# A change to a kernel

A Trainium2 kernel in Tile. Each change is traced through the code before it is run; then its result is given, and at the end why.

## The inputs

From the reference program:

~~~python
D_MODEL = 2048
BATCH = 1
SEQ = 256
DEPTH = 1
CHUNK = 64
MEM_LEN = 256
D_MIX = D_MODEL
D_POOL = D_MIX // 2
POOL_WINDOWS = (2, 4, 8, 16)
N_POOL_GROUPS = len(POOL_WINDOWS)
POOL_GROUP = D_POOL // N_POOL_GROUPS
D_GLA = D_MIX - D_POOL
GLA_HEADS = 4
GLA_DV = D_GLA // GLA_HEADS
GLA_DK = GLA_DV // 2
D_GLA_K = GLA_HEADS * GLA_DK
GLA_GATE_RANK = 16
GLA_GATE_TEMP = 16.0
XATTN_HEADS = 4
XATTN_HEAD_DIM = D_MODEL // XATTN_HEADS
D_FF = ((8 * D_MODEL // 3 + 255) // 256) * 256
RMS_EPS = 1e-6
IN_SPLITS = (D_POOL,
             D_POOL + D_GLA_K,
             D_POOL + 2 * D_GLA_K,
             D_POOL + 2 * D_GLA_K + D_GLA,
             D_POOL + 2 * D_GLA_K + 2 * D_GLA)
IN_COLS = D_POOL + 2 * D_GLA_K + 2 * D_GLA + GLA_GATE_RANK
kernel_name = "hymba_pool_gla_macaron_memxattn"
_drawn_inputs = setup_inputs
def setup_inputs(seed: int = 0) -> dict:
    key = jax.random.key(seed)
    ks = jax.random.split(key, 32)
    def dense(k, shape, fan_in):
        return jax.random.normal(k, shape, jnp.float32) * (fan_in ** -0.5)
    def gain(k, shape):
        return 1.0 + 0.02 * jax.random.normal(k, shape, jnp.float32)
    L = DEPTH
    return {
        "x": jax.random.normal(ks[0], (BATCH, SEQ, D_MODEL), jnp.float32),
        "mem": jax.random.normal(ks[1], (BATCH, MEM_LEN, D_MODEL), jnp.float32),
        "ffn1_norm": gain(ks[2], (L, D_MODEL)),
        "ffn1_w_gate": dense(ks[3], (L, D_MODEL, D_FF), D_MODEL),
        "ffn1_w_up": dense(ks[4], (L, D_MODEL, D_FF), D_MODEL),
        "ffn1_w_down": dense(ks[5], (L, D_FF, D_MODEL), D_FF),
        "mix_norm": gain(ks[6], (L, D_MODEL)),
        "w_in": dense(ks[7], (L, D_MODEL, IN_COLS), D_MODEL),
        "pool_w": dense(ks[8], (L, N_POOL_GROUPS, POOL_GROUP, POOL_GROUP), POOL_GROUP),
        "pool_scale": 1.0 + 0.1 * jax.random.normal(ks[9], (L, D_POOL), jnp.float32),
        "gla_w_a2": dense(ks[10], (L, GLA_GATE_RANK, D_GLA_K), GLA_GATE_RANK),
        "gla_b_a": 0.1 * jax.random.normal(ks[11], (L, D_GLA_K), jnp.float32),
        "gla_head_norm": gain(ks[12], (L, D_GLA)),
        "w_out": dense(ks[13], (L, D_MIX, D_MODEL), D_MIX),
        "xattn_norm": gain(ks[14], (L, D_MODEL)),
        "mem_norm": gain(ks[15], (L, D_MODEL)),
        "xattn_w_q": dense(ks[16], (L, D_MODEL, D_MODEL), D_MODEL),
        "xattn_w_kv": dense(ks[17], (L, D_MODEL, 2 * D_MODEL), D_MODEL),
        "xattn_w_o": dense(ks[18], (L, D_MODEL, D_MODEL), D_MODEL),
        "ffn2_norm": gain(ks[19], (L, D_MODEL)),
        "ffn2_w_gate": dense(ks[20], (L, D_MODEL, D_FF), D_MODEL),
        "ffn2_w_up": dense(ks[21], (L, D_MODEL, D_FF), D_MODEL),
        "ffn2_w_down": dense(ks[22], (L, D_FF, D_MODEL), D_FF),
        "final_norm": gain(ks[23], (D_MODEL,)),
    }
def setup_inputs(seed=0):
    import zlib
    import numpy as np
    out = dict(_drawn_inputs(seed))
    spreads = {}
    factors = {'ffn1_norm': 5.649,
     'mix_norm': 3.272,
     'gla_b_a': 3.692,
     'gla_head_norm': 8.0,
     'xattn_norm': 8.0,
     'mem_norm': 8.0,
     'ffn2_norm': 21.445,
     'final_norm': 8.263}
    for name, (base, spread) in spreads.items():
        noise = np.random.default_rng([zlib.crc32(name.encode()), seed]).standard_normal(out[name].shape)
        drawn = base * np.exp(spread * noise) if base else spread * noise
        out[name] = __import__('jax').numpy.asarray(drawn.astype(out[name].dtype))
    for name, factor in factors.items():
        out[name] = (out[name] * factor).astype(out[name].dtype)
    return out
~~~

## The kernel

This version passes the check below. Parts that the changes do not touch are left out, as marked.

~~~python
from contextlib import ExitStack
import concourse.bass as bass
import concourse.tile as tile
from concourse import mybir
from concourse.masks import make_identity
F32 = mybir.dt.float32
F32R = mybir.dt.float32r
AF = mybir.ActivationFunctionType
ALU = mybir.AluOpType
AX = mybir.AxisListType
PSUM = bass.MemoryType.PSUM
P = 128
D = 2048
S = 256
M = 256
FF = 5632
KT = D // P
NB = 512
CH = 64
H = 4
DK = 128
DV = 256
EPS = 1e-6
XHD = D // H
WINDOWS = (2, 4, 8, 16)
PAD = 16
G_FFN1, G_MIX, G_X, G_MEM, G_FFN2, G_PS, G_HN, G_BA, G_END = 0, 16, 32, 48, 64, 80, 88, 96, 100
class Stream:
    AHEAD = 2
    RAW = 3
    FIRST = 4
    def __init__(self):
        self.items = []
        self.units = []
        self.pending = []
    def _flush(self):
        due = [f for n, f in self.pending if n <= 0]
        self.pending = [(n, f) for n, f in self.pending if n > 0]
        self.items += [(None, f) for f in due]
# ... lines 40 to 52 stand in the diff
                continue
# ... lines 54 to 62 stand in the diff
    st = Stream()
    head = ctx.enter_context(tc.tile_pool(name="head", bufs=1))
    main = ctx.enter_context(tc.tile_pool(name="main", bufs=1))
    wpool = ctx.enter_context(tc.tile_pool(name="wpool", bufs=1))
    const = ctx.enter_context(tc.tile_pool(name="const", bufs=1))
    tmp = ctx.enter_context(tc.tile_pool(name="tmp", bufs=1))
    psum = ctx.enter_context(tc.tile_pool(name="psum", bufs=4, space=PSUM))
    scope = {"stack": None}
    def open_scope(name):
        def f():
            scope["stack"] = ExitStack()
            scope["pool"] = scope["stack"].enter_context(
                tc.tile_pool(name=name, bufs=1, reuse_waits="tile")
            )
        return f
    def close_scope():
        scope["stack"].close()
        scope["stack"] = None
    def ptile(name):
        return psum.tile([P, 2, NB], F32, tag="ps", name=name)
    def four(ps):
        return ps.rearrange("p a (b c) -> p (a b) c", c=S)
    cnt = [0]
    def uid(s):
# ... lines 87 to 95 stand in the diff
        for s in shape[1:]:
            n *= s
        t = pool.tile([shape[0], -(-n // LINE) * LINE], dt, tag=tag, name=name, bufs=bufs)[:, :n]
        if len(shape) == 3:
            t = t.rearrange("p (a b) -> p a b", b=shape[2])
        elif len(shape) == 4:
            t = t.rearrange("p (a b c) -> p a b c", b=shape[2], c=shape[3])
# ... lines 103 to 122 stand in the diff
    sums = ctl("sums", [P, 2])
    chain = ctl("chain", [P, 2, 8])
    X = main.tile([P, 2, D], F32, tag="X", name="X")
    xs = main.tile([P, KT, 2, S], F32R, tag="xs", name="xs")
# ... lines 127 to 129 left out
    def bc(r, n=2):
        return r.unsqueeze(1).to_broadcast([P, n, r.shape[1]])
    def f32(ap):
        return ap.bitcast(F32)
    def rsqrt(dst, sums, n, w):
        v, r = chain[:, 0, :w], chain[:, 1, :w]
        nc.vector.tensor_scalar(
            out=v, in0=sums, scalar1=0.25 / n, scalar2=0.25 * EPS, op0=ALU.mult, op1=ALU.add
# ... lines 138 to 140 left out
        if w == 1:
            nc.vector.tensor_scalar(
                out=v, in0=v, scalar1=dst, scalar2=r, op0=ALU.mult, op1=ALU.add
            )
        else:
            nc.vector.tensor_tensor(out=v, in0=v, in1=dst, op=ALU.mult)
# ... lines 147 to 153 stand in the diff
        nc.tensor.matmul(ps[:, t * P : (t + 1) * P], ones, d, start=True, stop=True)
    def split_scaled(dst, kt, src, scale):
        hi = nc.scalar.activation(dst[:, kt, 0, :], src, AF.Copy, scale=scale)
        nc.vector.scalar_tensor_tensor(
            out=dst[:, kt, 1, :], in0=src, scalar=scale, in1=f32(dst[:, kt, 0, :]),
            op0=ALU.mult, op1=ALU.subtract,
        )
        return hi
    def split(hi, lo, src):
        nc.scalar.copy(hi, src)
        nc.vector.tensor_tensor(out=lo, in0=src, in1=f32(hi), op=ALU.subtract)
    def split_pair(dst, kt, src):
        split(dst[:, kt : kt + 2, 0, :], dst[:, kt : kt + 2, 1, :], src)
    def row_squares(src, c):
# ... lines 168 to 174 stand in the diff
        if spread_too:
            diag["R"] = [diagonal(Rcol[:, t : t + 1]) for t in range(2)]
    def spread_norm():
# ... lines 178 to 183 stand in the diff
        nc.scalar.copy(c, ps[:, :, S:])
        nc.vector.tensor_tensor(out=dst, in0=ps[:, :, :S], in1=c, op=ALU.add)
        if scale is not None:
            nc.vector.tensor_tensor(out=dst, in0=dst, in1=bc(scale), op=ALU.mult)
    def block_a(srcs, act, evict, delays=(0, 1)):
        n_k = 4 * len(srcs)
        held = {}
        def unit(gi):
            def fn(wh, wl):
                if gi == 0:
                    held["ps"] = [ptile(uid("pa")) for _ in range(2)]
                wh, wl = (w.rearrange("p (k n) -> p k n", n=NB) for w in (wh, wl))
                for kk in range(4):
                    k = 4 * gi + kk
                    last = k == n_k - 1
                    a = act[:, k]
                    for n in range(4):
                        ps = held["ps"][n // 2][:, n % 2, :]
                        cols = slice(n * P, (n + 1) * P)
                        parts = [(ps, wh[:, kk, cols], a.rearrange("p a b -> p (a b)")),
                                 (ps[:, S:], wl[:, kk, cols], a[:, 0, :])]
                        if last:
                            parts.reverse()
                        for i, (o, w, x) in enumerate(parts):
                            nc.tensor.matmul(
                                o, w, x, start=k == 0 and i == 0, stop=last and i == 1
                            )
            return fn
        for gi, src in enumerate(srcs):
# ... lines 213 to 215 left out
    def products(ps, act, k, h, wh, wl, first, last):
        tok = slice(h * P, (h + 1) * P)
        parts = [(act[:, k, 0, tok], wh), (act[:, k, 0, tok], wl), (act[:, k, 1, tok], wh)]
        for i, (a, w) in enumerate(parts):
            nc.tensor.matmul(ps, a, w, start=first and i == 0, stop=last and i == 2)
    def block_t(srcs, act, evict, delays=(0, 0)):
        n_k = 2 * len(srcs)
        held = {}
        def unit(gi):
            def fn(wh, wl):
                if gi == 0:
                    held["ps"] = [ptile(uid("pt")) for _ in range(2)]
                wh, wl = (w.rearrange("p (k j n) -> p k j n", j=2, n=NB) for w in (wh, wl))
                for j in range(2):
                    for kk in range(2):
                        k = 2 * gi + kk
                        for h in range(2):
                            products(held["ps"][j][:, h, :], act, k, h, wh[:, kk, j], wl[:, kk, j],
                                     k == 0, k == n_k - 1)
            return fn
        for gi, src in enumerate(srcs):
# ... lines 237 to 242 stand in the diff
        def unit(gi):
            def fn(wh, wl):
                if gi == 0:
                    held["ps"] = ptile(uid("pb"))
                wh, wl = (w.rearrange("p (k n) -> p k n", n=NB) for w in (wh, wl))
                for kk in range(4):
                    k = 4 * gi + kk
                    for h in range(2):
                        products(held["ps"][:, h, :], act, k, h, wh[:, kk], wl[:, kk],
                                 k == 0, k == n_k - 1)
            return fn
        for gi, src in enumerate(srcs):
            st.unit(src, unit(gi))
        st.op(lambda: evict(held["ps"]), delay)
    def wload(dst, w, k0, n, n0, cols=NB):
# ... lines 258 to 260 left out
    def wblock(w, n0, k0=0, nk=KT):
        def src(k):
# ... lines 263 to 265 left out
    def wwide(w, n0, k0=0, nk=KT):
        def src(k):
            def load(raw):
                raw = raw.rearrange("p (k n) -> p k n", n=2 * NB)
                if len(loaded) < 3:
                    for kk in range(2):
                        parts = (0, NB) if not loaded else (0,)
                        for c in parts:
                            n = 2 * NB // len(parts)
                            wload(raw[:, kk : kk + 1, c : c + n], w, k + kk, 1, n0 + c, n)
                            next(first_loads, None)
                else:
                    wload(raw, w, k, 2, n0, 2 * NB)
                loaded.append(1)
            return load
        return [src(k0 + k) for k in range(0, nk, 2)]
    def wtwo(wa, wb, n0, k0=0, nk=KT):
        def src(k):
            def load(raw):
                raw = raw.rearrange("p (k j n) -> p k j n", j=2, n=NB)
                for j, w in enumerate((wa, wb)):
# ... lines 287 to 293 stand in the diff
        for name, at, n in names:
            queue.dma_start(t[at : at + n, :], I[name].rearrange("o (k p) -> (o k) p", p=P))
    def turn_gains(lo, hi):
        ps = ptile(uid("pgain"))
        nc.tensor.transpose(ps[:, 0, :P], rows["gain"], ident)
        nc.vector.tensor_copy(gains[:, lo:hi], ps[:, 0, lo:hi])
    def load_x(c):
        cols = slice(c * S, (c + 1) * S)
        nc.sync.dma_start(X[:, :, cols], I["x"][0].rearrange("(h p) d -> p h d", p=P)[:, :, cols])
# ... lines 303 to 307 left out
    def x_chunk(c):
        v = ptile(uid("px"))[:, 0, :].rearrange("p (a b) -> p a b", a=2)
        k = 2 * c
        for j in range(2):
            for h in range(2):
                nc.tensor.transpose(
                    v[:, j, h * P : (h + 1) * P], X[:, h, (k + j) * P : (k + j + 1) * P], ident
                )
        for j in range(2):
            rows["hi", c] = split_scaled(xs, k + j, v[:, j, :], gcol(G_FFN1 + k + j))
    def x_squares(c):
        with tc.issue_after(rows["hi", c].ins):
            row_squares([X[:, h, c * S : (c + 1) * S] for h in range(2)], c)
    def more_gains():
        gain_columns(
            [("mix_norm", G_MIX, 16), ("xattn_norm", G_X, 16), ("mem_norm", G_MEM, 16),
# ... lines 324 to 331 stand in the diff
            nc.vector.scalar_tensor_tensor(
                out=x, in0=ps, scalar=scale, in1=x, op0=ALU.mult, op1=ALU.add
            )
        return evict
    def fold(c, gain):
        v = four(ptile(uid("px")))
# ... lines 338 to 343 left out
        for j in range(4):
            split_scaled(xs, 4 * c + j, v[:, j, :], gcol(gain + 4 * c + j))
        for h in range(2):
            q = tmp.tile([P, NB], F32, tag="j", name=uid("j"), bufs=2)
# ... lines 348 to 350 left out
    def into_x(w, act, scale, gain=None, k0=0, nk=KT, spread_too=True):
        for b in range(2):
            block_t(wwide(w, b * 2 * NB, k0, nk), act, residual(scale, b))
            if gain is not None:
# ... lines 355 to 375 stand in the diff
            v = four(ptile(uid("ph")))
            for i in range(4):
                for h in range(2):
                    nc.tensor.transpose(
                        v[:, i, h * P : (h + 1) * P], g[:, h, i * P : (i + 1) * P], ident
                    )
            split(ys[:, k : k + 4, 0, :], ys[:, k : k + 4, 1, :], v)
# ... lines 383 to 395 stand in the diff
    st.op(lambda: turn_gains(0, G_MIX))
    for c in range(8):
        st.op(lambda c=c: x_chunk(c), c - 1)
    for c in range(8):
        st.op(lambda c=c: x_squares(c), 6)
    st.op(lambda: finish_norm(8, False), 7)
    st.op(more_gains, 8)
# ... lines 403 to 417 stand in the diff
        return t[:, : 2 * (S + PAD)].rearrange("p (a b) -> p a b", a=2)
    def as_four(t):
        return t[:, : 4 * S].rearrange("p (a b) -> p a b", a=4)
    def ev_pool(b):
        def evict(p, ps):
            g = 2 * b + p
            w = WINDOWS[g]
# ... lines 425 to 431 stand in the diff
                nc.vector.tensor_tensor(
                    out=dst[:, :, lo:L], in0=src[:, :, lo:L], in1=src[:, :, lo - n : L - n], op=ALU.add
                )
                src, dst, other, n = dst, other, dst, 2 * n
            nc.vector.scalar_tensor_tensor(
                out=src[:, :, PAD : PAD + w - 1], in0=src[:, :, PAD : PAD + w - 1], scalar=float(w),
                in1=bc(invc[:, : w - 1]), op0=ALU.mult, op1=ALU.mult,
            )
            nc.vector.scalar_tensor_tensor(
                out=src[:, :, PAD:], in0=src[:, :, PAD:], scalar=1.0 / w, in1=u[:, :, PAD:],
                op0=ALU.mult, op1=ALU.subtract,
            )
            split_pair(ys, 8 + 2 * g, src[:, :, PAD:])
# ... lines 445 to 450 left out
    def pool_unit(wh, wl):
        wh, wl = (w.rearrange("p (g t d) -> p g t d", g=4, t=2) for w in (wh, wl))
        for g in range(4):
            ps = ptile(uid("pp"))
            for dt in range(2):
                parts = [(w, ct, a) for ct in range(2) for w, a in ((wh, 0), (wl, 0), (wh, 1))]
# ... lines 457 to 470 left out
    def split_a(w, raw):
        src = raw[:, : KT * 16].rearrange("p (k c) -> p k c", c=16)
# ... lines 473 to 475 left out
    def a_unit(w):
        ps = mix["pa"] = ptile(uid("pa"))
        w = w.rearrange("p (k c) -> p k c", c=P)
        for k in range(KT):
            nc.tensor.matmul(
                ps[:, 0, :], w[:, k, :], xs[:, k].rearrange("p a b -> p (a b)"),
                start=k == 0, stop=k == KT - 1,
            )
    def ev_a():
        ps = mix["pa"]
        c = ctile()
# ... lines 487 to 498 stand in the diff
            nc.scalar.activation(z[:, h, :], v[:, h, :], AF.Identity, bias=gcol(G_BA + h))
        nc.scalar.activation(e, z, AF.Abs)
        nc.scalar.activation(e, e, AF.Exp, scale=-1.0)
        nc.scalar.activation(e, e, AF.Ln, bias=1.0)
        nc.vector.scalar_tensor_tensor(
            out=z, in0=z, scalar=0.0, in1=e, op0=ALU.min, op1=ALU.subtract
# ... lines 505 to 511 stand in the diff
        E = mt("E", [P, 4 * 4])
        nc.scalar.activation(E, ends.rearrange("p a b -> p (a b)"), AF.Exp, scale=1.0 / 16)
        nc.vector.tensor_tensor(
            out=e.rearrange("p h (c t) -> p (h c) t", t=CH),
            in0=ends.to_broadcast([P, 16, CH]),
# ... lines 517 to 523 stand in the diff
        nc.vector.tensor_tensor(out=F[:, 0, :], in0=Ev[:, :, 1], in1=Ev[:, :, 2], op=ALU.mult)
        nc.vector.tensor_tensor(out=F[:, 1, :], in0=Ev[:, :, 2], in1=Ev[:, :, 3], op=ALU.mult)
        nc.vector.tensor_tensor(out=F[:, 2, :], in0=F[:, 0, :], in1=Ev[:, :, 3], op=ALU.mult)
    def ev_q(p, ps):
        if p == 0:
            mt("q", [P, H, S])
# ... lines 530 to 536 stand in the diff
            mt("k", [P, H, S])
        k = mix["k"][:, 2 * p : 2 * p + 2, :]
        joined(ps, k)
        nc.vector.tensor_tensor(out=k, in0=k, in1=mix["e"][:, 2 * p : 2 * p + 2, :], op=ALU.mult)
    block_a(wblock(w_in, 0), xs, ev_pool(0))
    block_a(wblock(w_in, NB), xs, ev_pool(1))
    st.unit(load_a, a_unit, split_a)
    st.op(ev_a)
    st.op(decay, 2)
    block_a(wblock(w_in, 2 * NB), xs, ev_q)
# ... lines 547 to 549 left out
        st.op(lambda g=g: pool_out(g))
    def ev_v(b):
        def evict(ps):
            if b == 0:
                mt("v", [P, 2, 2 * NB])
                s = mt("ST", [P, 2, S])
                nc.gpsimd.memset(s[64:128, 0, 0:CH], 0.0)
                nc.gpsimd.memset(s[64:128, 1, 2 * CH : 3 * CH], 0.0)
            for h in range(2):
                nc.scalar.activation(
                    mix["v"][:, h, b * NB : (b + 1) * NB], ps[:, h, :], AF.Copy, scale=Rcol[:, h : h + 1]
                )
# ... lines 562 to 567 left out
        at = (0, 3 * CH, 5 * CH)
# ... lines 569 to 576 left out
        ps = ptile(uid("pq"))
# ... lines 578 to 607 left out
    def head_norms(b):
# ... lines 609 to 618 left out
        mix["diag"] = [diagonal(r[:, i : i + 1]) for i in range(4)]
    def head_scale(b):
        ps = ptile(uid("ps"))
        for i in range(4):
            spread(ps[:, i // 2, :], i % 2, mix["diag"][i])
        for i in range(2):
            oz = mix["oz", b][:, 2 * i : 2 * i + 2, :]
            nc.vector.tensor_tensor(out=oz, in0=oz, in1=bc(ps[:, i, :S]), op=ALU.mult)
    def ev_g(b):
# ... lines 628 to 634 stand in the diff
                    out=t[:, vt, :], in0=mix["oz", b][:, 2 * p + vt, :], scalar=gcol(G_HN + 2 * h + vt),
                    in1=t[:, vt, :], op0=ALU.mult, op1=ALU.mult,
                )
            split_pair(ys, 8 + 2 * h, t)
        return evict
    for b in range(2):
        block_b(wblock(w_in, (4 + b) * NB), xs, ev_v(b))
# ... lines 642 to 646 left out
        st.op(lambda b=b: head_norms(b), 4)
        st.op(lambda b=b: head_scale(b), 5)
# ... lines 649 to 668 left out
    def mem_fold(c):
        v = four(ptile(uid("tm")))
        for j in range(4):
            for h in range(2):
                nc.tensor.transpose(
                    v[:, j, h * P : (h + 1) * P],
                    xa[f"mem{h}"][:, c * NB + j * P : c * NB + (j + 1) * P], ident,
                )
        for j in range(4):
            split_scaled(xs, 4 * c + j, v[:, j, :], gcol(G_MEM + 4 * c + j))
    st.op(mem_in, 2)
    st.op(mem_norm, 6)
    into_x(I["w_out"][0], ys, 1.0, G_X)
    w_q, w_kv, w_o = I["xattn_w_q"][0], I["xattn_w_kv"][0], I["xattn_w_o"][0]
# ... lines 683 to 689 stand in the diff
        if p == 0:
            xt("K", [P, 4, 2, M], F32R, tag="kv", bufs=2)
        t = ttile()
        joined(ps, t)
        split_pair(xa["K"], 2 * p, t)
    def ev_V(ps):
        V = xt("V", [P, 2, 2, XHD], F32R, tag="kv", bufs=2)
        split(V[:, :, 0, :], V[:, :, 1, :], ps)
    def logits(h):
        ps = ptile(uid("pl"))
        for t in range(2):
            tok = slice(t * P, (t + 1) * P)
            parts = [(d, a, b) for d in range(4) for a, b in ((0, 0), (0, 1), (1, 0))]
# ... lines 703 to 707 left out
        scale = XHD ** -0.5
# ... lines 709 to 721 left out
        ps = ptile(uid("pt"))
# ... lines 723 to 725 left out
                    ps[:, mtile, t * P : (t + 1) * P], xa["P"][:, t, mtile * P : (mtile + 1) * P], ident
# ... lines 727 to 729 left out
    def values(h):
        for p in range(2):
            ps = ptile(uid("pv"))
            for d in range(2):
                col = slice((2 * p + d) * P, (2 * p + d + 1) * P)
                parts = [(m, a, b) for m in range(2) for a, b in ((0, 0), (0, 1), (1, 0))]
# ... lines 736 to 741 left out
    for h in range(H):
        if h == H - 1:
            for c in range(4):
                st.op(lambda c=c: mem_fold(c), c + 2)
        block_a(wblock(w_q, h * NB), xs, ev_Q(h))
    for h in range(H):
        block_a(wblock(w_kv, h * NB), xs, ev_K)
        st.op(lambda h=h: logits(h), 2)
        st.op(lambda h=h: probs(h), 3)
# ... lines 751 to 761 stand in the diff
            down_end(wd, k0, nk)
        else:
            into_x(wd, ys, 0.5, None, k0, nk)
    def down_end(wd, k0, nk):
        acc_ps, kept = {}, []
        def mm(b, k, h, wh, wl):
            wh, wl = (w.rearrange("p (k j n) -> p k j n", j=2, n=NB) for w in (wh, wl))
            for j in range(2):
                nb = 2 * b + j
                if nb not in acc_ps:
# ... lines 772 to 775 left out
                if k == nk - 2:
                    end_evict(nb, h)
        def unit(b, k):
            def fn(wh, wl):
                for h in range(2):
                    mm(b, k, h, wh, wl)
            return fn
        def end_unit(b):
            def fn(wh, wl):
                kept.append((wh, wl))
                mm(b, nk - 2, 0, wh, wl)
# ... lines 787 to 794 stand in the diff
            )
            nc.scalar.activation(o, xn, AF.Square, accum_out=ss[:, h, nb : nb + 1])
            if nb < 3 or h == 0:
                nc.gpsimd.tensor_tensor(out=o, in0=xn, in1=fin["gB"][:, cols], op=ALU.mult)
        def row_factor(h):
            nc.vector.tensor_reduce(out=sums[:, h : h + 1], in_=ss[:, h, :4], axis=AX.X, op=ALU.add)
            rsqrt(Rcol[:, h : h + 1], sums[:, h : h + 1], D, 1)
        def finish(h, c, engine=None):
            cols = slice(c * NB, (c + 1) * NB)
            x, o, r = fin[c][:, h, :], X[:, h, cols], Rcol[:, h : h + 1]
            if h == 1 and c == 3:
                nc.vector.scalar_tensor_tensor(
                    out=o, in0=o, scalar=r, in1=fin["gB"][:, cols], op0=ALU.mult, op1=ALU.mult
                )
            elif engine is nc.scalar:
                nc.scalar.activation(o, x, AF.Copy, scale=r)
            else:
                nc.vector.tensor_scalar_mul(o, x, r)
            nc.sync.dma_start(out[0, h * P : (h + 1) * P, cols], o)
        def second_half():
            row_factor(0)
            finish(0, 0, nc.scalar)
            finish(0, 3)
            mm(0, nk - 2, 1, *kept[0])
            finish(0, 1, nc.scalar)
            finish(0, 2)
            mm(1, nk - 2, 1, *kept[1])
            row_factor(1)
            for c in range(4):
                finish(1, c, nc.scalar if c == 1 else None)
# ... lines 825 to 864 stand in the diff
        'ffn2_w_up', 'ffn2_w_down', 'final_norm']
_OUT = (1, S, D)
def program(shapes):
    import concourse.bacc as _bacc
# ... lines 869 to 884 left out
~~~

## The check

Each version is built for the chip and then run in the instruction-level simulator with its race detector on. The run must end, and the outputs must be finite and agree with the reference within bounds. A version can fail by a data race, a semaphore race, a deadlock, NaN or inf, wrong values, a read of memory that it has not written, or a refusal by the build. The simulator fills memory that was never written with NaN and refuses most reads of bytes that still belong to an earlier tile. Tile gives a tile its slot at its first write; tiles of one tag take their slots in the order in which the code first writes them, while other ready work may be reordered; a deadlock over slots is found when the kernel is built.

## Change 1, to the kernel above

~~~diff
--- before.py
+++ after.py
@@ -40,13 +40,13 @@
     def op(self, f, after=0):
         self.pending.append((after, f))
         self._flush()
-    def unit(self, load, f, split=None):
+    def unit(self, load, f, split=None, prepare=None):
         self.items.append((len(self.units), f))
-        self.units.append((load, split))
+        self.units.append((load, split, prepare))
         self.pending = [(n - 1, h) for n, h in self.pending]
         self._flush()
-    def emit(self, load, split):
-        done, w = -1, {}
+    def emit(self, load, prepare, split):
+        done, w, late = -1, {}, []
         for u, f in self.items:
             if u is None:
                 f()
@@ -54,9 +54,20 @@
             ahead = 1 if u < self.FIRST else self.AHEAD
             while done < min(u + ahead, len(self.units) - 1):
                 done += 1
-                w[done] = split(done, self.units[done][1])
-                if done + self.RAW < len(self.units):
-                    load(done + self.RAW)
+                while late:
+                    late.pop(0)()
+                if done + 1 < len(self.units):
+                    prepare(done + 1, self.units[done + 1][2])
+                w[done], rest = split(done, self.units[done][1])
+                def finish(done=done, rest=rest):
+                    if rest:
+                        rest()
+                    if done + self.RAW < len(self.units):
+                        load(done + self.RAW)
+                if rest:
+                    late.append(finish)
+                else:
+                    finish()
             f(*w.pop(u))
 def build(ctx, tc, I, out):
     nc = tc.nc
@@ -87,9 +98,9 @@
         cnt[0] += 1
         return f"{s}{cnt[0]}"
     def ctile():
-        return tmp.tile([P, 2, S], F32, tag="c", name=uid("c"), bufs=2)
+        return scope["pool"].tile([P, 2, S], F32, tag="c", name=uid("c"), bufs=2)
     def ttile():
-        return tmp.tile([P, 2, S], F32, tag="t", name=uid("t"), bufs=3)
+        return scope["pool"].tile([P, 2, S], F32, tag="t", name=uid("t"), bufs=3)
     LINE = 32
     def whole_lines(pool, shape, dt, tag, name, bufs=1):
         n = 1
@@ -103,20 +114,14 @@
         return t
     def ctl(name, shape):
         return whole_lines(const, shape, F32, name, name)
-    ident = head.tile([P, 480], F32, tag="ident", name="ident")[:, :P]
+    ident = head.tile([P, P], F32, tag="ident", name="ident")
     make_identity(nc, ident)
     ones = const.tile([P, P], F32, tag="ones", name="ones")
     nc.vector.memset(ones, 1.0)
     invc = ctl("invc", [P, PAD])
     for t in range(PAD):
         nc.gpsimd.memset(invc[:, t : t + 1], 1.0 / (t + 1))
-    keep = const.tile([P, S], F32, tag="keep", name="keep")
-    nc.gpsimd.memset(keep, 1.0)
-    for c in range(S // CH):
-        nc.gpsimd.memset(keep[:, c * CH : c * CH + 1], 0.0)
     gains = ctl("gains", [P, G_END])
-    wa2 = const.tile([32, H * DK], F32, tag="wa2", name="wa2")
-    R = const.tile([P, S], F32, tag="R", name="R")
     Rcol = ctl("Rcol", [P, 2])
     Rm = ctl("Rm", [P, 2])
     ss = ctl("ss", [P, 2, 8])
@@ -147,7 +152,7 @@
             nc.vector.tensor_tensor(out=v, in0=v, in1=r, op=ALU.add)
         nc.vector.reciprocal(out=dst, in_=v)
     def diagonal(col):
-        d = tmp.tile([P, P], F32, tag="diag", name=uid("diag"), bufs=4)
+        d = scope["pool"].tile([P, P], F32, tag="diag", name=uid("diag"), bufs=4)
         nc.vector.tensor_scalar_mul(d, ident, col)
         return d
     def spread(ps, t, d):
@@ -168,7 +173,7 @@
         for h in range(2):
             j = tmp.tile([P, S], F32, tag="j", name=uid("j"), bufs=2)
             nc.scalar.activation(j, src[h], AF.Square, accum_out=ss[:, h, c : c + 1])
-    diag = {}
+    diag, rows = {}, {}
     def finish_norm(n, spread_too=True):
         nc.vector.tensor_reduce(out=sums, in_=ss[:, :, :n], axis=AX.X, op=ALU.add)
         rsqrt(Rcol, sums, D, 2)
@@ -178,6 +183,7 @@
         ps = ptile(uid("ps"))
         for t in range(2):
             spread(ps[:, 0, :], t, diag["R"][t])
+        R = rows["R"] = scope["pool"].tile([P, S], F32, tag="R", name=uid("R"))
         nc.vector.tensor_copy(R, ps[:, 0, :S])
     def joined(ps, dst, scale=None):
         c = ctile()
@@ -237,6 +243,115 @@
             st.unit(src, unit(gi))
         for j in range(2):
             st.op(lambda j=j: evict(j, held["ps"][j]), delays[j])
+    def part_sums(act, ext, i, g):
+        t = scope["pool"].tile([P, 4 * NB], F32, tag="T", name=uid("T"))
+        a = t[:, :NB].rearrange("p (k s) -> p k s", k=2)
+        e = t[:, NB : 2 * NB].rearrange("p (n s) -> p n s", n=4)
+        nc.vector.tensor_tensor(
+            out=a, in0=f32(act[:, 2 * g : 2 * g + 2, 0, :]), in1=f32(act[:, 2 * g : 2 * g + 2, 1, :]),
+            op=ALU.add,
+        )
+        a11, a21, a12, a22 = (a[:, k, h * P : (h + 1) * P] for k in range(2) for h in range(2))
+        nc.vector.tensor_tensor(out=e[:, 3], in0=a11, in1=a21, op=ALU.subtract)
+        nc.vector.tensor_tensor(out=e[:, 1], in0=a22, in1=a21, op=ALU.subtract)
+        nc.vector.scalar_tensor_tensor(
+            out=e[:, 2], in0=e[:, 1], scalar=-1.0, in1=a11, op0=ALU.mult, op1=ALU.subtract
+        )
+        nc.vector.tensor_tensor(out=e[:, 0], in0=a12, in1=e[:, 2], op=ALU.add)
+        split(ext[:, i, 0], ext[:, i, 1], e)
+    def add_weights(u, raw):
+        t = scope["pool"].tile([P, 4 * NB], F32, tag="T", name=f"T{u}")
+        w = raw.rearrange("p (b n) -> p b n", n=NB)
+        v = t.rearrange("p (b n) -> p b n", n=NB)
+        nc.vector.tensor_tensor(
+            out=v[:, 0:2], in0=w[:, 1:3], in1=w[:, 0:1].to_broadcast([P, 2, NB]), op=ALU.add
+        )
+        nc.vector.tensor_tensor(out=v[:, 2], in0=v[:, 0], in1=w[:, 2], op=ALU.add)
+        nc.vector.tensor_tensor(out=v[:, 3], in0=v[:, 2], in1=w[:, 3], op=ALU.add)
+        return t
+    def split_seven(u, raw, t):
+        th, tl = (
+            wpool.tile([P, 4 * NB], F32R, tag=n, name=f"{n}{u}", bufs=st.AHEAD + 1)
+            for n in ("wh", "wl")
+        )
+        split(th, tl, t)
+        parts = [x.rearrange("p (b n) -> p b n", n=NB) for x in (th, tl)]
+        def rest():
+            r = [scope["pool"].tile([P, 3 * NB], F32R, tag=n, name=f"{n}{u}") for n in ("xh", "xl")]
+            split(*r, raw[:, NB:])
+            parts.extend(x.rearrange("p (b n) -> p b n", n=NB) for x in r)
+        return [parts], rest
+    def seven(banks, act, ext, i, g, first, later, weights):
+        th, tl, rh, rl = weights
+        k0, k1, lo, hi = 2 * g, 2 * g + 1, slice(0, P), slice(P, S)
+        a11, a12, a22 = ([act[:, k, p, t] for p in range(2)] for k, t in ((k0, lo), (k1, lo), (k1, hi)))
+        n4, n1, s2, s3 = ([ext[:, i, p, n] for p in range(2)] for n in range(4))
+        table = {
+            "P1": (a11, rh[:, 0], rl[:, 0]), "P3": (n4, rh[:, 1], rl[:, 1]),
+            "P2": (a12, rh[:, 2], rl[:, 2]), "P5": (n1, th[:, 0], tl[:, 0]),
+            "P7": (s3, th[:, 1], tl[:, 1]), "P6": (s2, th[:, 2], tl[:, 2]),
+            "P4": (a22, th[:, 3], tl[:, 3]),
+        }
+        order = ("P1", "P7", "P5", "P6", "P2", "P3", "P4") if first else (
+            "P1", "P2", "P3", "P7", "P5", "P6", "P4")
+        for n in order:
+            (a, b), wh, wl = table[n]
+            for j, (x, w) in enumerate(((a, wh), (a, wl), (b, wh))):
+                nc.tensor.matmul(
+                    banks[n], x, w, start=first and j == 0,
+                    stop=not later and n in ("P1", "P5", "P6", "P7") and j == 2,
+                )
+    def block_s(srcs, act, ext, pairs, evict, delays=(0, 0)):
+        held, n = {}, len(srcs)
+        def open_banks():
+            a, b, c, d = (ptile(uid("pt")) for _ in range(4))
+            held["ps"] = (d, c)
+            held["parts"] = (a, b)
+            held["banks"] = {
+                "P1": a[:, 0], "P6": a[:, 1], "P7": b[:, 0], "P5": b[:, 1],
+                "P2": c[:, 0], "P4": c[:, 1], "P3": d[:, 0],
+            }
+        def unit_s(g):
+            def fn(weights):
+                if g == pairs[0]:
+                    open_banks()
+                seven(held["banks"], act, ext, pairs.index(g), g, g == pairs[0], g != pairs[-1],
+                      weights)
+            return fn
+        def unit_p(g):
+            def fn(wh, wl):
+                wh, wl = (w.rearrange("p (k j n) -> p k j n", j=2, n=NB) for w in (wh, wl))
+                for j in (1, 0):
+                    for h in range(2):
+                        for kk in range(2):
+                            fresh = (j, h) == (0, 1) and g == min(set(range(n)) - set(pairs)) and kk == 0
+                            products(held["ps"][j][:, h, :], act, 2 * g + kk, h, wh[:, kk, j],
+                                     wl[:, kk, j], fresh, g == n - 1 and kk == 1)
+            return fn
+        def combine():
+            e = held["e"] = scope["pool"].tile([P, 4, NB], F32, tag="sg", name=uid("sg"), bufs=2)
+            a, b = held["parts"]
+            nc.scalar.copy(e[:, 0], a[:, 0])
+            nc.vector.tensor_tensor(out=e[:, 3], in0=a[:, 1], in1=e[:, 0], op=ALU.add)
+            nc.vector.tensor_tensor(
+                out=e[:, 1:3], in0=b, in1=e[:, 3:4].to_broadcast([P, 2, NB]), op=ALU.add
+            )
+            nc.vector.tensor_tensor(out=e[:, 3], in0=b[:, 1], in1=e[:, 1], op=ALU.add)
+        def join(j):
+            e = held["e"][:, 0:2] if j else held["e"][:, 2:4]
+            nc.vector.tensor_tensor(
+                out=e, in0=held["ps"][j], in1=e, op=ALU.add if j else ALU.subtract
+            )
+            evict(j, e)
+        for g, src in enumerate(srcs):
+            if g in pairs:
+                st.unit(src, unit_s(g), split_seven, add_weights)
+                if g == pairs[-1]:
+                    st.op(combine)
+            else:
+                st.unit(src, unit_p(g))
+        for j in (1, 0):
+            st.op(lambda j=j: join(j), delays[j])
     def block_b(srcs, act, evict, delay=0):
         n_k = 4 * len(srcs)
         held = {}
@@ -287,7 +402,6 @@
                     wload(raw[:, :, j, :], w, k, 2, n0)
             return load
         return [src(k0 + k) for k in range(0, nk, 2)]
-    rows = {}
     def gain_columns(names, queue):
         t = rows["gain"] = scope["pool"].tile([P, P], F32, tag="gain", name=uid("gain"), bufs=2)
         nc.vector.memset(t, 0.0)
@@ -324,8 +438,6 @@
              ("ffn2_norm", G_FFN2, 16), ("pool_scale", G_PS, 8), ("gla_head_norm", G_HN, 8),
              ("gla_b_a", G_BA, 4)], nc.sync,
         )
-        for i in range(2):
-            nc.sync.dma_start(wa2[16 * i : 16 * i + 16, :], I["gla_w_a2"][0])
     def residual(scale, b):
         def evict(j, ps):
             x = X[:, :, (2 * b + j) * NB : (2 * b + j + 1) * NB]
@@ -355,21 +467,39 @@
                 for j in range(2):
                     st.op(lambda c=2 * b + j: fold(c, gain), 1)
         if gain is not None:
-            st.op(lambda: finish_norm(4, spread_too), 1)
+            st.op(lambda: finish_norm(4, spread_too), 2)
             if spread_too:
-                st.op(spread_norm, 2)
+                st.op(spread_norm, 3)
     FF_PARTS = ((0, 4), (4, 4), (8, 3))
+    PAIRS = (0, 2, 4)
+    def pair_sums(g, delay):
+        def f():
+            if g == PAIRS[0]:
+                rows["xe"] = scope["pool"].tile(
+                    [P, len(PAIRS), 2, 4, P], F32R, tag="xe", name=uid("xe")
+                )
+            part_sums(xs, rows["xe"], PAIRS.index(g), g)
+        st.op(f, delay)
+    class Ext:
+        def __getitem__(self, i):
+            return rows["xe"][i]
     def ffn(wg, wu, wd, down):
         gate = {}
-        def ev_gate(j, ps):
-            g = gate[j] = scope["pool"].tile([P, 2, NB], F32, tag="sg", name=uid("sg"), bufs=4)
+        def hidden():
+            e = scope["pool"].tile([P, 4, NB], F32, tag="sg", name=uid("sg"), bufs=2)
+            return {0: e[:, 2:4], 1: e[:, 0:2]}
+        def ev_gate(j, c, fresh):
+            if fresh and fresh == 1 + j:
+                gate["new"] = hidden()
+            g = gate["new"][j] if fresh else c
+            gate[j] = g
             for h in range(2):
-                nc.scalar.activation(g[:, h, :], ps[:, h, :], AF.Silu, scale=Rcol[:, h : h + 1])
-        def ev_up(j, ps):
+                nc.scalar.activation(g[:, h, :], c[:, h, :], AF.Silu, scale=Rcol[:, h : h + 1])
+        def ev_up(j, c):
             g = gate[j]
             for h in range(2):
                 nc.vector.scalar_tensor_tensor(
-                    out=g[:, h, :], in0=ps[:, h, :], scalar=Rcol[:, h : h + 1], in1=g[:, h, :],
+                    out=g[:, h, :], in0=c[:, h, :], scalar=Rcol[:, h : h + 1], in1=g[:, h, :],
                     op0=ALU.mult, op1=ALU.mult,
                 )
         def turn(g, k):
@@ -383,13 +513,22 @@
         for lo, n in FF_PARTS:
             for b in range(0, n - 1, 2):
                 n0 = (lo + b) * NB
-                block_t(wwide(wg, n0), xs, ev_gate)
-                block_t(wwide(wu, n0), xs, ev_up)
+                if lo == b == 0:
+                    block_t(wwide(wg, n0), xs, lambda j, ps: ev_gate(j, ps, 1))
+                else:
+                    block_s(wwide(wg, n0), xs, Ext(), PAIRS, lambda j, c: ev_gate(j, c, 0))
+                block_s(wwide(wu, n0), xs, Ext(), PAIRS, ev_up)
+                held = {}
+                st.op(lambda held=held: held.update(gate))
+                wait = PAIRS[-1] + 2 if b + 2 < n - 1 else 1
                 for j in range(2):
-                    st.op(lambda j=j, b=b: turn(gate[j], 4 * (b + j)), 1)
+                    st.op(lambda j=j, b=b, held=held: turn(held[j], 4 * (b + j)), wait)
             if n % 2:
                 def both(j, ps):
-                    (ev_up if j else ev_gate)(0, ps)
+                    if j:
+                        ev_up(0, ps)
+                    else:
+                        ev_gate(0, ps, 1)
                 block_t(wtwo(wg, wu, (lo + n - 1) * NB), xs, both)
                 st.op(lambda n=n: turn(gate[0], 4 * (n - 1)), 1)
             down(wd, 4 * lo, 4 * n, lo + n == FF // NB)
@@ -403,15 +542,26 @@
     st.op(lambda: turn_gains(G_MIX, G_END), 20)
     def down_first(wd, k0, nk, last):
         into_x(wd, ys, 0.5, G_MIX if last else None, k0, nk)
+    for g in PAIRS:
+        pair_sums(g, 5)
     ffn(I["ffn1_w_gate"][0], I["ffn1_w_up"][0], I["ffn1_w_down"][0], down_first)
-    st.op(close_scope, 2)
-    st.op(open_scope("s_mix"), 2)
+    st.op(close_scope, 1)
+    st.op(open_scope("s_mix"), 1)
     w_in = I["w_in"][0]
     mix = {}
     def mt(name, shape, tag=None, bufs=1):
         t = whole_lines(scope["pool"], shape, F32, tag or name, uid(name), bufs)
         mix[name] = t
         return t
+    def mixer_constants():
+        keep = mt("keep", [P, S])
+        nc.gpsimd.memset(keep, 1.0)
+        for c in range(S // CH):
+            nc.gpsimd.memset(keep[:, c * CH : c * CH + 1], 0.0)
+        wa2 = mt("wa2", [32, H * DK])
+        for i in range(2):
+            nc.sync.dma_start(wa2[16 * i : 16 * i + 16, :], I["gla_w_a2"][0])
+    st.op(mixer_constants, 2)
     def m4():
         return scope["pool"].tile([P, 2 * 2 * (S + PAD)], F32, tag="m4", name=uid("m4"), bufs=3)
     def as_pad(t):
@@ -425,7 +575,7 @@
             u, s0, s1 = (as_pad(m4()) for _ in range(3))
             L = S + PAD
             nc.gpsimd.memset(u[:, :, :PAD], 0.0)
-            joined(ps, u[:, :, PAD:], R)
+            joined(ps, u[:, :, PAD:], rows["R"])
             src, dst, other, n = u, s0, s1, 1
             while n < w:
                 lo = 2 * n - 1
@@ -487,12 +637,12 @@
         t = mt("aT", [32, S])
         nc.scalar.copy(c[:32, 0, :], ps[:32, 0, S:])
         nc.vector.tensor_tensor(out=t, in0=ps[:32, 0, :S], in1=c[:32, 0, :], op=ALU.add)
-        nc.vector.tensor_tensor(out=t, in0=t, in1=R[:32, :], op=ALU.mult)
+        nc.vector.tensor_tensor(out=t, in0=t, in1=rows["R"][:32, :], op=ALU.mult)
     def decay():
         v = four(ptile(uid("pz")))
         for h in range(H):
             nc.tensor.matmul(
-                v[:, h, :], wa2[:, h * DK : (h + 1) * DK], mix["aT"], start=True, stop=True
+                v[:, h, :], mix["wa2"][:, h * DK : (h + 1) * DK], mix["aT"], start=True, stop=True
             )
         z, e, cum = (as_four(m4()) for _ in range(3))
         for h in range(H):
@@ -505,7 +655,7 @@
         )
         for h in range(H):
             nc.vector.tensor_tensor_scan(
-                out=cum[:, h, :], data0=keep, data1=z[:, h, :], initial=0.0,
+                out=cum[:, h, :], data0=mix["keep"], data1=z[:, h, :], initial=0.0,
                 op0=ALU.mult, op1=ALU.add,
             )
         ends = cum.rearrange("p h (c t) -> p (h c) t", t=CH)[:, :, CH - 1 : CH]
@@ -517,7 +667,7 @@
             in1=cum.rearrange("p h (c t) -> p (h c) t", t=CH), op=ALU.subtract,
         )
         nc.scalar.activation(e, e, AF.Exp, scale=1.0 / 16)
-        nc.gpsimd.tensor_tensor(out=e, in0=e, in1=bc(R, H), op=ALU.mult)
+        nc.gpsimd.tensor_tensor(out=e, in0=e, in1=bc(rows["R"], H), op=ALU.mult)
         mix["e"] = e
         Ev = E.rearrange("p (h c) -> p h c", c=4)
         F = mt("F", [P, 3, 4])
@@ -530,7 +680,7 @@
         q = mix["q"][:, 2 * p : 2 * p + 2, :]
         joined(ps, q)
         nc.vector.scalar_tensor_tensor(
-            out=q, in0=q, scalar=DK ** -0.5, in1=bc(R), op0=ALU.mult, op1=ALU.mult
+            out=q, in0=q, scalar=DK ** -0.5, in1=bc(rows["R"]), op0=ALU.mult, op1=ALU.mult
         )
     def ev_k(p, ps):
         if p == 0:
@@ -628,7 +778,7 @@
         def evict(p, ps):
             h = 2 * b + p
             t = ttile()
-            joined(ps, t, R)
+            joined(ps, t, rows["R"])
             nc.scalar.activation(t, t, AF.Silu)
             for vt in range(2):
                 nc.vector.scalar_tensor_tensor(
@@ -683,7 +833,7 @@
     def ev_Q(h):
         def evict(p, ps):
             t = ttile()
-            joined(ps, t, R)
+            joined(ps, t, rows["R"])
             split_pair(ys, 4 * h + 2 * p, t)
         return evict
     def ev_K(p, ps):
@@ -751,11 +901,11 @@
         block_b(wblock(w_kv, D + h * NB), xs, ev_V)
         st.op(lambda h=h: values(h), 1)
     into_x(w_o, ys, 1.0, G_FFN2, spread_too=False)
-    st.op(close_scope, 2)
-    st.op(open_scope("s_ffn2"), 2)
+    st.op(close_scope, 1)
+    st.op(open_scope("s_ffn2"), 1)
     fin = {}
     def last_gain():
-        fin["gB"] = scope["pool"].tile([P, D], F32, tag="gB", name="gB")
+        fin["gB"] = scope["pool"].tile([P, D], F32, tag="T", name="gB")
         nc.sync.dma_start(fin["gB"], I["final_norm"].partition_broadcast(P))
     def down_last(wd, k0, nk, last):
         if last:
@@ -787,8 +937,9 @@
             return fn
         def end_evict(nb, h):
             cols = slice(nb * NB, (nb + 1) * NB)
-            if h == 0:
-                fin[nb] = scope["pool"].tile([P, 2, NB], F32, tag="sg", name=uid("O"), bufs=4)
+            if h == 0 and nb % 2 == 0:
+                e = scope["pool"].tile([P, 4, NB], F32, tag="sg", name=uid("O"), bufs=2)
+                fin[nb], fin[nb + 1] = e[:, 0:2], e[:, 2:4]
             xn, o = X[:, h, cols], fin[nb][:, h, :]
             nc.vector.scalar_tensor_tensor(
                 out=xn, in0=acc_ps[nb][:, h, :], scalar=0.5, in1=xn, op0=ALU.mult, op1=ALU.add
@@ -825,40 +976,47 @@
         def ready_sqrt():
             tc.keep_in_program_order(nc.scalar.activation(sums, Rcol, AF.Sqrt))
         st.op(ready_sqrt, 8)
+        st.op(last_gain, 2)
         for b in range(2):
             for i, src in enumerate(wwide(wd, b * 2 * NB, k0, nk - 2)):
                 st.unit(src, unit(b, 2 * i))
         for b in range(2):
             st.unit(wwide(wd, b * 2 * NB, k0 + nk - 2, 2)[0], end_unit(b))
         st.op(second_half)
-    st.op(last_gain, 20)
+    for n, g in enumerate(PAIRS):
+        pair_sums(g, 3 + n)
     ffn(I["ffn2_w_gate"][0], I["ffn2_w_up"][0], I["ffn2_w_down"][0], down_last)
     st.op(close_scope)
-    raws = {}
+    raws, summed = {}, {}
+    def prepare(u, f):
+        if f:
+            summed[u] = f(u, raws[u])
     def load(u):
         raws[u] = wpool.tile([P, 4 * NB], F32, tag="raw", name=f"raw{u}", bufs=st.RAW)
         st.units[u][0](raws[u])
     def split_unit(u, own):
         raw = raws.pop(u)
+        if own is split_seven:
+            return split_seven(u, raw, summed.pop(u))
         parts = [
             wpool.tile([P, 4 * NB], F32R, tag=t, name=f"{t}{u}", bufs=st.AHEAD + 1)
             for t in (("wh",) if own else ("wh", "wl"))
         ]
         if own:
             own(parts[0], raw)
-            return parts
+            return parts, None
         hi, lo = parts
         step = {0: NB, 1: 2 * NB, 2: 2 * NB}.get(u, 4 * NB)
         for c in range(0, 4 * NB, step):
             part = slice(c, c + step)
             split(hi[:, part], lo[:, part], raw[:, part])
-        return hi, lo
+        return (hi, lo), None
     open_scope("s_ffn1")()
     load_x(0)
     gain_columns([("ffn1_norm", G_FFN1, 16)], nc.scalar)
     for u in range(st.RAW):
         load(u)
-    st.emit(load, split_unit)
+    st.emit(load, prepare, split_unit)
 _INS = ['x', 'mem', 'ffn1_norm', 'ffn1_w_gate', 'ffn1_w_up', 'ffn1_w_down', 'mix_norm', 'w_in',
         'pool_w', 'pool_scale', 'gla_w_a2', 'gla_b_a', 'gla_head_norm', 'w_out', 'xattn_norm',
         'mem_norm', 'xattn_w_q', 'xattn_w_kv', 'xattn_w_o', 'ffn2_norm', 'ffn2_w_gate',
~~~

### Trace

1. Hunks in order.
 - `Stream`: units gain `prepare`; `emit` runs `prepare(done + 1)`, collects `late` finishes and delays `load(done + RAW)` for them.
 - `ctile`, `ttile`, `diag`, `R`, `keep`, `wa2` move from `tmp`/`const` into the open scope; `ident` shrinks to [P,128].
 - New `part_sums`, `add_weights`, `split_seven`, `seven`, `block_s`: tags `T`, `xh`, `xl`, `xe`, `sg`; four `ps` tiles, so all eight PSUM banks.
 - `into_x`: `finish_norm` at 2, `spread_norm` at 3; scopes close and open at 1.
 - `ffn`: `sg` becomes [P,4,NB] with bufs=2; `turn` waits 6 or 1.
 - `gB` takes tag `T` inside `down_end`; the output halves share `sg`; `split_unit` returns (parts, rest).

2. Algebra: do seven products give the 2x2 block product? With `raw` as (k n), blocks w0..w3 = b11,b12,b21,b22. v0=b11+b12, v1=b11+b21, v2=b11+b12+b21, v3=the sum of all four. e3=a11-a21, e1=a22-a21, e2=a21-a22-a11, e0=a12+e2.
 P1=a11·b12, P2=a12·b22, so c[:,0]+e[0] = C12.
 P1+P6+P7 = a21·b12 - a22(b11+b12+b21); adding P4=a22·v3 gives C22.
 P1+P6+P5 = a21·b21 - a22·b21 - a11·b11 - a11·b21; P3 minus this is a12·b21+a11·b11 = C11.
 P1+P5+P6+P7 = -(a21·b11+a22·b21); `subtract` from d[:,1] gives C21.
 `combine` forms exactly these: e1=b0+e3 (P7), e2=b1+e3 (P5), then e3=b1+e1. `join(1)` uses e[0:2] with c, `join(0)` e[2:4] with d. All signs agree.

3. Accumulation flags. Banks a0=P1, a1=P6, b0=P7, b1=P5, c0=P2, c1=P4, d0=P3 each receive one start, at g=0, j=0. d1 has no product of `seven`; `fresh` is true for (j,h)=(0,1), g=1, kk=0 and starts it. For c0, c1 and d0 `fresh` is false, so units 1,3,5,6,7 add. Since first_mm clears a whole 2 KiB bank and every group has its own bank, the Trainium skill's PSUM rule on two groups sharing a bank is not touched. Stops fall at g=4 for a, b, and at g=7, kk=1 for c, d.

4. Emit. Are `raws[done + 1]` and the four weight parts there in time? Initially 0,1,2 are loaded. At done=7, `late` is empty, unit 9 is loaded, and `prepare(8)` reads raw8. At done=8, `late` is empty, `split_seven(8)` leaves a `finish`; at done=9 it runs first, extending `parts` and loading unit 11, before `prepare(10)`. `f(8)` runs once done is 10, so `th, tl, rh, rl = weights` finds four. The next `xh` write, rest(10), comes at done=11, after `f(8)` in the code. bufs=1 therefore cycles. The last units are ordinary, so no `finish` is left over.

5. Tag `T`, bufs=1. `add_weights(8)` is at done=7, reached before `f(5)`; `part_sums` runs after unit 4 at the latest in both ffns (delays 5; 3,4,5), hence earlier. T(8) is read by `split_seven(8)` at done=8, before T(10) at done=9. `gB` comes after every `block_s`, at unit 2 of the last down, and is read only in the end units.

6. `part_sums` sources. ffn1: pair 4 reads xs k=8,9, written by `x_chunk(4)` at delay 3. ffn2: fold(2) writes k=8..11 at delay 1. `rows["xe"]` is made by g=0, first in both. `Ext()[:, i, p, n]` resolves to that tile at run of the unit.

7. `sg`, two slots. First gate (`block_t`) takes sg1 in `hidden` (j=0: 1==1+0; j=1 reuses "new"). Up `combine` takes sg2, freed after `ev_up`. Gate b=2 `combine` takes sg2's slot after unit g=4; `turn` of sg1 falls after g=5; up b=2 takes sg1's slot afterwards. No cycle. In the end, O tiles for nb=0 and nb=2 take both slots, h==0 first.

8. PSUM slots, four. Within `block_s` all are held from g=0 until `combine` after g=4. Turns at wait 6 come after g=5 and take a and b's slots. Does another op ask for `ps` between g=0 and g=4? `turn_gains(G_MIX, G_END), 20` fires after unit 19. Units: gate 0-7, up 8-15, gate b=2 16-23; unit 19 is g=3. So `pgain` is traced while a,b,c,d are live, and its slot needs `combine`, traced after unit 20. The matmuls of unit 20 write tiles already placed and read nothing of `pgain`; tag order is not broken if they go first, and ready work may be reordered. No dependency cycle exists; the transpose is merely late. `gains` of G_MIX are wanted far later, by fold.

9. Other places before `block_s`: after down parts, `residual` runs at delay 0, and turns at wait 1 sit in `block_t` units with two tiles held. Four slots come free.

10. Scope timing. After ffn1: unit 1 runs fold, fold, close, open; unit 2 `finish_norm` (diag in s_mix) and `mixer_constants`; unit 3 `spread_norm` makes `rows["R"]`. First `ev_pool` comes after unit 4 (16 k-tiles at four per unit). `mix["keep"]` and `mix["wa2"]` precede `decay`. Lines 649 to 668 are left out; the xattn scope's opening cannot be read, but `R` is made from whichever scope is open at its spread.

11. Space in the ffn scope, bytes per partition: X 16384, xs 32768, ys 32768 (taken as like xs; its line is left out), wpool 9×8192=73728: 155648. const: ones 512, invc 128, gains 512, five 128s 640: 1792. ident 512. tmp j 2×2048=4096. Outer 162048. Scope: T 8192, xh and xl 12288, xe 3·2·4·128·4=12288, sg 16384, gain 1024: 50176. Total 212224, against about 212,800: about 600 bytes spare. s_mix gains 4096+6144+2048+1024+1024+2048, which the outer pools lose, and ident shrinks: no growth.

12. Operands. `join` and `combine` each take one PSUM input beside SBUF, as the Trainium skill's PSUM page requires of VectorE; gpsimd gets only SBUF. `scalar.copy(a[:,0])` and the vector read of a[:,1] lie in different banks, and Tile orders same-bank pairs of two engines within a tile. Shapes: e[:,3:4] broadcasts to [P,2,512]; raw[:,NB:] is [P,1536] like xh.

13. Rounding: sums are fp32 and split again in hi/lo, three products each; the seven-product form multiplies error by a small factor only. Not likely to pass the bound.

14. Weighing: no certain fault was found. The riskiest new access is `pgain` against the four held `ps` tiles, closed by `turn_gains` having no consumer in unit 20; the next is the margin of about 600 bytes, which rests partly on an unseen `ys` line. The forecast is a pass, with a slot deadlock or space refusal as the residual risk.

Verdict before the run: it passes the check (chance of passing: 75 in 100).

### Result

The version passed the check. It also gave the right result on a Trainium2 chip.

## Why change 1 passed

A near version deadlocked:

~~~text
DeadlockException: Deadlock detected!
Tile raw273_10625 (needed by I-10626, InstDMACopy from kernel.py::373) is waiting for a slot of tag 'raw' of pool 'wpool' (bufs=3); all of that tag's slots are held by raw270_10477, raw271_10509, raw272_10545.
Tile T270_10537 (needed by I-10538, InstTensorTensor from kernel.py::266) is waiting for a slot of tag 'T' of pool 's_ffn2' (bufs=1); all of that tag's slots are held by gB_10503.
Tile xh272_10696 (needed by I-10698, InstTensorCopy from kernel.py::168) is waiting for a slot of tag 'xh' of pool 's_ffn2' (bufs=1); all of that tag's slots are held by xh270_10621.
[cut]
~~~

From that version to this one:

~~~diff
--- before.py
+++ after.py
@@ -977,4 +977,5 @@
             tc.keep_in_program_order(nc.scalar.activation(sums, Rcol, AF.Sqrt))
         st.op(ready_sqrt, 8)
+        st.op(last_gain, 2)
         for b in range(2):
             for i, src in enumerate(wwide(wd, b * 2 * NB, k0, nk - 2)):
@@ -983,5 +984,4 @@
             st.unit(wwide(wd, b * 2 * NB, k0 + nk - 2, 2)[0], end_unit(b))
         st.op(second_half)
-    st.op(last_gain, 20)
     for n, g in enumerate(PAIRS):
         pair_sums(g, 3 + n)
~~~

It holds because `gB` takes the single slot of tag `T` only after the last `add_weights` tile. `last_gain` allocates `tag="T"`, and `gB` is still read in the end units (`in1=fin["gB"][:, cols]`), so it keeps that slot almost to the end of the scope. The line that keeps this right is `st.op(last_gain, 2)` inside `down_end`, which runs after every `block_s` of `ffn` has been emitted; no later unit asks for `T`.

In the near version, `st.op(last_gain, 20)` stood before the second `ffn`. It fired after that call's twentieth unit, inside the first gate `block_s`, with the up `block_s` and all later ones still to come. Counted from the blocks and the trip counts of the loops, that `ffn` likely begins at unit 246, so unit 270 is g=0 of the following up block, the first weight unit needing `T` after `gB`.

The message agrees: `T270_10537` waits while `gB_10503` holds tag `T`. The waits of `xh272_10696` on `xh270_10621` and of `raw273_10625` on `raw270_10477` likely follow from it, since unit 270 cannot advance. The rule, one slot for `bufs=1` given in the order of first writes, comes from the message and the stated Tile rule.

The trace in hindsight. The forecast was right. Step 5 decided it: "`gB` comes after every `block_s`" is the protection that the near version lacked. Step 14, though, named `pgain` and the margin of about 600 bytes as the riskiest places and passed over `gB`, so the real risk was reached but not ranked.

Step 4's "unit 9 is loaded" at done=7 holds only as a state, not as what that turn does: `load(done + self.RAW)` with `RAW = 3` loads unit 10 there; unit 9 was loaded at done=6. Nothing later rests on it. Step 5 is false in saying that `gB` "is read only in the end units": `second_half`, an op after them, reads it too, through `mm(0, nk - 2, 1, *kept[0])`, which ends in `end_evict`, and through `finish` for `h == 1 and c == 3`. That does no harm, since no later unit asks for `T`. The other sums recount correctly, 212224 bytes included.

Step 10's xattn scope and step 11's `ys` rested on left-out lines. The pass settles the space, slot and `pgain` doubts for the build, and the chip run gave the right result.

To carry over. When a long-lived tile is moved onto a `bufs=1` tag that a repeating unit also uses, count at which unit its first write is emitted and whether any later unit still asks for that tag before its last read.
